# Activation halves split just before the down projection, and the first mixer weights split ahead into a shared buffer family

A Trainium2 kernel in Tile, reviewed for correctness before it was run.

## The reference

~~~python
import jax
import jax.numpy as jnp
from jax import lax
import numpy as np
D_MODEL = 1024
BATCH = 1
SEQ = 512
DEPTH = 1
HEAD_DIM = 64
ATTN_WIDTH = D_MODEL // 2
N_ATTN_HEADS = ATTN_WIDTH // HEAD_DIM
N_KV_HEADS = 2
KV_WIDTH = N_KV_HEADS * HEAD_DIM
WINDOW = 128
BLOCK = 128
ROPE_THETA = 500000.0
ROTARY_DIM = HEAD_DIM // 4
POOL_WINDOWS = (2, 4, 8, 16)
N_POOL_GROUPS = len(POOL_WINDOWS)
POOL_WIDTH = D_MODEL // 2
POOL_GROUP_WIDTH = POOL_WIDTH // N_POOL_GROUPS
MIX_WIDTH = ATTN_WIDTH + POOL_WIDTH
IN_WIDTH = ATTN_WIDTH + 2 * KV_WIDTH + POOL_WIDTH
D_FF = 2816
EPS = 1e-6
kernel_name = 'hybrid_window_gqa_multiscale_pool_macaron'
def rms_norm(x, g):
    xf = x.astype(jnp.float32)
    y = xf * lax.rsqrt(jnp.mean(xf * xf, axis=-1, keepdims=True) + EPS)
    return (y * g.astype(jnp.float32)).astype(x.dtype)
def swiglu(x, w_gate, w_up, w_down):
    return (jax.nn.silu(x @ w_gate) * (x @ w_up)) @ w_down
def rope_tables(positions):
    inv_freq = ROPE_THETA ** (-jnp.arange(0, ROTARY_DIM, 2, dtype=jnp.float32) / ROTARY_DIM)
    ang = positions.astype(jnp.float32)[:, None] * inv_freq[None, :]
    emb = jnp.concatenate([ang, ang], axis=-1)
    return jnp.cos(emb)[None, :, None, :], jnp.sin(emb)[None, :, None, :]
def apply_partial_rope(t, cos, sin):
    tf = t.astype(jnp.float32)
    rot, rest = tf[..., :ROTARY_DIM], tf[..., ROTARY_DIM:]
    half = ROTARY_DIM // 2
    rot_half = jnp.concatenate([-rot[..., half:], rot[..., :half]], axis=-1)
    rot = rot * cos + rot_half * sin
    return jnp.concatenate([rot, rest], axis=-1).astype(t.dtype)
def window_attention(q, k, v, sink):
    B, S, H, D = q.shape
    nb = S // BLOCK
    G = H // N_KV_HEADS
    qb = q.reshape(B, nb, BLOCK, N_KV_HEADS, G, D)
    def bands(t):
        tp = jnp.pad(t, ((0, 0), (BLOCK, BLOCK), (0, 0), (0, 0)))
        tb = tp.reshape(B, nb + 2, BLOCK, N_KV_HEADS, D)
        return jnp.concatenate([tb[:, :-2], tb[:, 1:-1], tb[:, 2:]], axis=2)
    kb, vb = bands(k), bands(v)
    scores = jnp.einsum('bnqkgd,bnskd->bnkgqs', qb, kb,
                        preferred_element_type=jnp.float32) * (D ** -0.5)
    qpos = jnp.arange(nb)[:, None] * BLOCK + jnp.arange(BLOCK)[None, :]
    kpos = jnp.arange(nb)[:, None] * BLOCK + jnp.arange(3 * BLOCK)[None, :] - BLOCK
    dist = qpos[:, :, None] - kpos[:, None, :]
    valid = (jnp.abs(dist) <= WINDOW) & (kpos[:, None, :] >= 0) & (kpos[:, None, :] < S)
    scores = jnp.where(valid[None, :, None, None], scores, -1e30)
    sink_l = sink.astype(jnp.float32).reshape(N_KV_HEADS, G)[None, None, :, :, None, None]
    m = jnp.maximum(jnp.max(scores, axis=-1, keepdims=True), sink_l)
    p = jnp.exp(scores - m)
    denom = jnp.sum(p, axis=-1, keepdims=True) + jnp.exp(sink_l - m)
    p = (p / denom).astype(v.dtype)
    out = jnp.einsum('bnkgqs,bnskd->bnqkgd', p, vb)
    return out.reshape(B, S, H * D)
def multiscale_pool(u, w_pool, pool_scale):
    B, S, _ = u.shape
    uf = u.astype(jnp.float32)
    csum = jnp.concatenate([jnp.zeros((B, 1, POOL_WIDTH), jnp.float32),
                            jnp.cumsum(uf, axis=1)], axis=1)
    t = jnp.arange(S)
    means = []
    for gi, w in enumerate(POOL_WINDOWS):
        cg = csum[..., gi * POOL_GROUP_WIDTH:(gi + 1) * POOL_GROUP_WIDTH]
        half = w // 2
        def win_mean(lo, hi):
            a = jnp.clip(lo, 0, S)
            b = jnp.clip(hi + 1, 0, S)
            s = jnp.take(cg, b, axis=1) - jnp.take(cg, a, axis=1)
            return s / (b - a).astype(jnp.float32)[None, :, None]
        means.append(0.5 * (win_mean(t - half, t + half - 1) + win_mean(t - half + 1, t + half)))
    mean = jnp.concatenate(means, axis=-1)
    d = (mean - uf).reshape(B, S, N_POOL_GROUPS, POOL_GROUP_WIDTH)
    y = jnp.einsum('bsgc,gcd->bsgd', d, w_pool.astype(jnp.float32)).reshape(B, S, POOL_WIDTH)
    return (y * pool_scale.astype(jnp.float32)).astype(u.dtype)
def setup_inputs(seed: int = 0) -> dict:
    key = jax.random.key(seed)
    ks = jax.random.split(key, 18)
    f32 = jnp.float32
    L = DEPTH
    def nrm(k, shape, scale):
        return jax.random.normal(k, shape, f32) * scale
    def gain(k, shape, s=0.05):
        return 1.0 + s * jax.random.normal(k, shape, f32)
    return {
        'x': nrm(ks[0], (BATCH, SEQ, D_MODEL), 1.0),
        'ffn1_norm': gain(ks[1], (L, D_MODEL)),
        'ffn1_w_gate': nrm(ks[2], (L, D_MODEL, D_FF), D_MODEL ** -0.5),
        'ffn1_w_up': nrm(ks[3], (L, D_MODEL, D_FF), D_MODEL ** -0.5),
        'ffn1_w_down': nrm(ks[4], (L, D_FF, D_MODEL), D_FF ** -0.5),
        'mix_norm': gain(ks[5], (L, D_MODEL)),
        'w_in': nrm(ks[6], (L, D_MODEL, IN_WIDTH), D_MODEL ** -0.5),
        'sink_logits': nrm(ks[7], (L, N_ATTN_HEADS), 0.5),
        'pool_w': nrm(ks[8], (L, N_POOL_GROUPS, POOL_GROUP_WIDTH, POOL_GROUP_WIDTH), POOL_GROUP_WIDTH ** -0.5),
        'pool_scale': gain(ks[9], (L, POOL_WIDTH), 0.1),
        'w_out': nrm(ks[10], (L, MIX_WIDTH, D_MODEL), MIX_WIDTH ** -0.5),
        'ffn2_norm': gain(ks[11], (L, D_MODEL)),
        'ffn2_w_gate': nrm(ks[12], (L, D_MODEL, D_FF), D_MODEL ** -0.5),
        'ffn2_w_up': nrm(ks[13], (L, D_MODEL, D_FF), D_MODEL ** -0.5),
        'ffn2_w_down': nrm(ks[14], (L, D_FF, D_MODEL), D_FF ** -0.5),
        'final_norm': gain(ks[15], (D_MODEL,)),
    }
def reference(x, ffn1_norm, ffn1_w_gate, ffn1_w_up, ffn1_w_down, mix_norm, w_in,
              sink_logits, pool_w, pool_scale, w_out, ffn2_norm, ffn2_w_gate,
              ffn2_w_up, ffn2_w_down, final_norm):
    B, S, _ = x.shape
    positions = jnp.arange(S, dtype=jnp.int32)
    cos, sin = rope_tables(positions)
    h = x
    for l in range(DEPTH):
        h = h + 0.5 * swiglu(rms_norm(h, ffn1_norm[l]), ffn1_w_gate[l], ffn1_w_up[l], ffn1_w_down[l])
        u = rms_norm(h, mix_norm[l]) @ w_in[l]
        q, k, v, pc = jnp.split(u, [ATTN_WIDTH, ATTN_WIDTH + KV_WIDTH, ATTN_WIDTH + 2 * KV_WIDTH], axis=-1)
        q = apply_partial_rope(q.reshape(B, S, N_ATTN_HEADS, HEAD_DIM), cos, sin)
        k = apply_partial_rope(k.reshape(B, S, N_KV_HEADS, HEAD_DIM), cos, sin)
        v = v.reshape(B, S, N_KV_HEADS, HEAD_DIM)
        a = window_attention(q, k, v, sink_logits[l])
        p = multiscale_pool(pc, pool_w[l], pool_scale[l])
        h = h + jnp.concatenate([a, p], axis=-1) @ w_out[l]
        h = h + 0.5 * swiglu(rms_norm(h, ffn2_norm[l]), ffn2_w_gate[l], ffn2_w_up[l], ffn2_w_down[l])
    return rms_norm(h, final_norm)
_drawn_inputs = setup_inputs
def setup_inputs(seed=0):
    import zlib
    import numpy as np
    out = dict(_drawn_inputs(seed))
    spreads = {}
    factors = {'sink_logits': 64.0, 'ffn2_norm': 3.277}
    for name, (base, spread) in spreads.items():
        noise = np.random.default_rng([zlib.crc32(name.encode()), seed]).standard_normal(out[name].shape)
        drawn = base * np.exp(spread * noise) if base else spread * noise
        out[name] = jnp.asarray(drawn.astype(out[name].dtype))
    for name, factor in factors.items():
        out[name] = (out[name] * factor).astype(out[name].dtype)
    return out
~~~

## The kernel before

This version passed the check below.

~~~python
from contextlib import ExitStack
import concourse.bass as bass
import concourse.tile as tile
from concourse import mybir
from concourse.masks import make_identity
from concourse._compat import with_exitstack
F32 = mybir.dt.float32
F32R = mybir.dt.float32r
AF = mybir.ActivationFunctionType
ALU = mybir.AluOpType
P = 128
D = 1024
S = 512
DFF = 2816
KD = D // P
NF = DFF // P
NT = S // P
HD = 64
NH = 8
EPS = 1e-6
NEG = -1e30
F0 = 3
WARM = 10
AFTER = 11
EARLY = 12
LAG = 4
WIN_POOL = (0, 1, 3, 5)
WOUT_POOL = (0, 3, 6)
POOL_W = (2, 4, 8, 16)
PAD = 8
@with_exitstack
def encoder_layer(ctx: ExitStack, tc: tile.TileContext, xT, w1h, w1gu, w1d, win, wout, w2h, w2gu, w2d,
                  gains, gfin, sinks, poolw, pscale, cosT, sinT, edges, out):
    nc = tc.nc
    base = ctx.enter_context(tc.tile_pool(name="base", bufs=1))
    wts = ctx.enter_context(tc.tile_pool(name="wts", bufs=2))
    psp = ctx.enter_context(tc.tile_pool(name="psp", bufs=8, space=bass.MemoryType.PSUM))
    small = base.tile([P, 96], F32, name="small")
    def cut(a, n):
        return small[:, a:a + n]
    def bank():
        return psp.tile([P, S], F32, name="ps", tag="ps")
    units = [(w1h, i) for i in range(KD // 2)] + [(w1gu, i) for i in range(NF - F0)]
    units += [(w1d, i) for i in range(NF // 2)] + [(win, i) for i in range(5)]
    units += [(wout, i) for i in range(4)] + [(w2h, i) for i in range(KD // 2)]
    units += [(w2gu, i) for i in range(NF - F0)] + [(w2d, i) for i in range(NF // 2)]
    stream = {"asked": 0, "raw": None, "ready": []}
    early = {}
    def load(i, between=None):
        src, j = units[i]
        n = src.shape[-1] // 2
        if i in early:
            return early.pop(i)
        raw = wts.tile([P, 2048], F32, name="raw", tag="raw", bufs=2)
        if i == 0:
            for q in range(4):
                between(q)
                queue = nc.sync if q else nc.scalar
                queue.dma_start(raw[:, q * n // 2:(q + 1) * n // 2], src[j][:, q * n // 2:(q + 1) * n // 2])
        else:
            nc.sync.dma_start(raw[:, :2 * n], src[j])
        return raw, n
    def split_next():
        i, half = stream["asked"] // 2, stream["asked"] % 2
        if i == len(units):
            return
        if half == 0 and i:
            stream["raw"] = load(i)
        raw, n = stream["raw"]
        src = raw[:, half * n:(half + 1) * n]
        spare = stream.get("spare")
        if spare:
            wh, wl = spare.pop(0)
        else:
            wh = wts.tile([P, 1024], F32R, name="wh", tag="wh", bufs=4)[:, :n]
            wl = wts.tile([P, 1024], F32R, name="wl", tag="wl", bufs=4)[:, :n]
        m = n // 2 if stream["asked"] == 0 else n
        on_pool = WIN_POOL if units[i][0] is win else WOUT_POOL if units[i][0] is wout else ()
        sub = nc.gpsimd if 2 * units[i][1] + half in on_pool else nc.vector
        for c in range(0, n, m):
            nc.scalar.copy(wh[:, c:c + m], src[:, c:c + m])
            sub.tensor_tensor(wl[:, c:c + m], src[:, c:c + m], wh[:, c:c + m].bitcast(F32),
                              op=ALU.subtract)
        stream["asked"] += 1
        stream["ready"].append((wh, wl))
    def weights(ahead=2):
        while len(stream["ready"]) <= ahead and stream["asked"] < 2 * len(units):
            split_next()
        return stream["ready"].pop(0)
    def keep_awake(ps, n):
        for _ in range(n):
            nc.tensor.matmul(ps[:, 0:P], lhsT=ones, rhs=ones, start=True, stop=True)
    def mm3(ps, ah, al, bh, bl, start, stop):
        nc.tensor.matmul(ps, lhsT=ah, rhs=bh, start=start, stop=False)
        nc.tensor.matmul(ps, lhsT=ah, rhs=bl, start=False, stop=False)
        nc.tensor.matmul(ps, lhsT=al, rhs=bh, start=False, stop=stop)
    ones = base.tile([P, P], F32, name="ones")
    h = base.tile([P, KD, S], F32, name="h", tag="h")
    gain = cut(8, 24).rearrange("p (n k) -> p n k", n=3)
    def xload(*ks):
        for k in ks:
            nc.sync.dma_start(h[:, k, :], xT[:, k, :])
    def start(q):
        if q == 0:
            nc.gpsimd.dma_start(gain, gains)
        xload(*((0,), (1,), (2,), (3,))[q])
    stream["raw"] = load(0, start)
    nc.vector.memset(ones, 1.0)
    warm = cut(0, 1)
    nc.scalar.copy(warm, ones[:, 0:1])
    ps = bank()
    keep_awake(ps, WARM)
    early[1] = load(1)
    xload(4, 5, 6, 7)
    sink = cut(32, 8).rearrange("p (n k) -> p n k", n=1)
    nc.gpsimd.dma_start(sink[:, 0, :], sinks)
    psc = cut(40, 4)
    nc.gpsimd.dma_start(psc, pscale)
    ident = base.tile([P, P], F32, name="ident")
    make_identity(nc, ident)
    epsb = cut(48, 1)
    nc.vector.memset(epsb, EPS)
    acc = base.tile([P, S], F32, name="acc")
    rstd = base.tile([P, S], F32, name="rstd")
    rtmp = base.tile([P, S], F32, name="rtmp")
    xh = base.tile([P, KD, S], F32R, name="xh", tag="xh")
    xl = base.tile([P, KD, S], F32R, name="xl", tag="xl")
    def norm_in(n, k, xh, xl):
        g = gain[:, n, k:k + 1]
        nc.scalar.activation(xh[:, k, :], h[:, k, :], AF.Copy, scale=g)
        nc.vector.scalar_tensor_tensor(xl[:, k, :], h[:, k, :], g, xh[:, k, :].bitcast(F32),
                                       op0=ALU.mult, op1=ALU.subtract)
        if n:
            squares(k)
    def squares(k):
        if k == 0:
            nc.scalar.activation(acc, h[:, k, :], AF.Square)
        else:
            sq = base.tile([P, S], F32, name="sq", tag="u", bufs=2)
            nc.scalar.activation(sq, h[:, k, :], AF.Square)
            nc.gpsimd.tensor_tensor(acc, acc, sq, op=ALU.add)
    nst = cut(56, 12).rearrange("p (n k) -> p n k", n=3)
    def newton(r, v, b):
        nc.vector.reciprocal(r, b)
        nc.vector.tensor_tensor(b, r, r, op=ALU.mult)
        nc.vector.tensor_tensor(b, b, v, op=ALU.mult)
        nc.vector.tensor_scalar(b, b, -0.5, 1.5, op0=ALU.mult, op1=ALU.add)
        nc.vector.tensor_tensor(r, r, b, op=ALU.mult)
    def norm_sums():
        ps = bank()
        for t in range(NT):
            nc.tensor.matmul(ps[:, t:t + 1], lhsT=acc[:, t * P:(t + 1) * P], rhs=ones[:, 0:1],
                             start=True, stop=True)
        r, v, b = (nst[:, j, :] for j in range(3))
        nc.scalar.activation(b, ps[:, 0:NT], AF.Sqrt, scale=1.0 / D, bias=epsb)
        nc.vector.tensor_scalar(v, ps[:, 0:NT], 1.0 / D, EPS, op0=ALU.mult, op1=ALU.add)
        newton(r, v, b)
        for t in range(NT):
            nc.vector.tensor_scalar(rtmp[:, t * P:(t + 1) * P], ident, r[:, t:t + 1], None, op0=ALU.mult)
        return ps
    def norm_spread(ps):
        nc.tensor.matmul(ps, lhsT=ones, rhs=rtmp, start=True, stop=True)
        nc.scalar.copy(rstd, ps)
    def gate_up(xh, xl, act, tmp, after_first, before=None, each=None):
        def glu(f, pg, pu):
            t1 = tmp.tile([P, S], F32, name="t1", tag="t1", bufs=2)
            t2 = tmp.tile([P, S], F32, name="t2", tag="t2", bufs=2)
            nc.vector.tensor_tensor(t1, pg, rstd, op=ALU.mult)
            nc.scalar.activation(t2, t1, AF.Sigmoid)
            nc.gpsimd.tensor_tensor(t2, t2, t1, op=ALU.mult)
            nc.vector.tensor_tensor(t1, pu, t2, op=ALU.mult)
            nc.gpsimd.tensor_tensor(t1, t1, rstd, op=ALU.mult)
            ah, al = act(f)
            nc.scalar.copy(ah, t1)
            nc.gpsimd.tensor_tensor(al, t1, ah.bitcast(F32), op=ALU.subtract)
        banks = [bank() for _ in range(2 * F0)]
        for k in range(KD):
            wh, wl = weights(1 if k else 0)
            if before is not None:
                before(k)
            cols = [(i, slice(i * P, (i + 1) * P)) for i in range(2 * F0)]
            x, y = xh[:, k, :], xl[:, k, :]
            if k == 0:
                for i, c in cols:
                    nc.tensor.matmul(banks[i], lhsT=wh[:, c], rhs=x, start=True, stop=False)
                for i, c in cols:
                    nc.tensor.matmul(banks[i], lhsT=wh[:, c], rhs=y, start=False, stop=False)
                for i, c in cols:
                    nc.tensor.matmul(banks[i], lhsT=wl[:, c], rhs=x, start=False, stop=False)
            else:
                for i, c in cols:
                    mm3(banks[i], wh[:, c], wl[:, c], x, y, False, k == KD - 1)
        after = after_first()
        for f in range(F0, NF):
            pb = []
            for u in range(2):
                wh, wl = weights()
                ps = bank()
                for k in range(KD):
                    c = slice(k * P, (k + 1) * P)
                    mm3(ps, wh[:, c], wl[:, c], xh[:, k, :], xl[:, k, :], k == 0, k == KD - 1)
                    if f == F0 and u == 0 and k == 4:
                        norm_spread(after)
                        for j in range(F0):
                            glu(j, banks[j], banks[F0 + j])
                pb.append(ps)
            glu(f, pb[0], pb[1])
            if each is not None:
                each(f)
    def down(act, tokens_first, finish):
        banks = [bank() for _ in range(8)]
        def one(i, k, wh, wl, last):
            ah, al = act(k)
            if tokens_first:
                t, c = slice((i // 2) * P, (i // 2 + 1) * P), slice((i % 2) * 512, (i % 2 + 1) * 512)
                mm3(banks[i], ah[:, t], al[:, t], wh[:, c], wl[:, c], k == 0, last)
            else:
                c = slice(i * P, (i + 1) * P)
                mm3(banks[i], wh[:, c], wl[:, c], ah, al, k == 0, last)
        kept, hold = [], 4 if tokens_first else 2
        for k in range(NF):
            if tokens_first and stream["asked"] == 2 * len(units) - 2:
                w2 = base.tile([P, 4, 1024], F32R, name="w2", tag="xl")
                stream["spare"] = [(w2[:, 0, :], w2[:, 1, :]), (w2[:, 2, :], w2[:, 3, :])]
            wh, wl = weights()
            if k < NF - hold:
                for i in range(8):
                    one(i, k, wh, wl, False)
            else:
                kept.append((k, wh, wl))
        for i in range(8):
            for k, wh, wl in kept:
                one(i, k, wh, wl, k == NF - 1)
            finish(i, banks[i])
    with tc.tile_pool(name="ffn1", bufs=1) as fp:
        a1h = fp.tile([P, NF, S], F32R, name="a1h")
        a1l = fp.tile([P, NF, S], F32R, name="a1l")
        def first_norm(k):
            norm_in(0, k, xh, xl)
            if k >= LAG:
                squares(k - LAG)
        def first_sums():
            for k in range(KD - LAG, KD):
                squares(k)
            return norm_sums()
        gate_up(xh, xl, lambda f: (a1h[:, f, :], a1l[:, f, :]), fp, first_sums,
                before=first_norm)
        yh = base.tile([P, KD, S], F32R, name="yh", tag="xh")
        yl = base.tile([P, KD, S], F32R, name="yl", tag="xl")
        def finish1(i, ps):
            nc.vector.scalar_tensor_tensor(h[:, i, :], ps, 0.5, h[:, i, :], op0=ALU.mult, op1=ALU.add)
            norm_in(1, i, yh, yl)
        down(lambda f: (a1h[:, f, :], a1l[:, f, :]), False, finish1)
    def weave(main, fill):
        done = 0
        for i, step in enumerate(main):
            step()
            while done < len(fill) and done * len(main) < (i + 1) * len(fill):
                fill[done]()
                done += 1
        for step in fill[done:]:
            step()
    with tc.tile_pool(name="mix", bufs=1) as mp:
        cr = mp.tile([P, S], F32, name="cr")
        sr = mp.tile([P, S], F32, name="sr")
        nc.scalar.dma_start(cr, cosT)
        nc.scalar.dma_start(sr, sinT)
        edge = mp.tile([P, 128], F32, name="edge")[:, :30]
        nc.scalar.dma_start(edge, edges)
        pw = base.tile([P, 4, P], F32, name="pw", tag="u", bufs=2)
        nc.scalar.dma_start(pw, poolw)
        pwh = mp.tile([P, 4, P], F32R, name="pwh")
        pwl = mp.tile([P, 4, P], F32R, name="pwl")
        nc.gpsimd.tensor_copy(pwh, pw)
        nc.gpsimd.tensor_tensor(pwl, pw, pwh.bitcast(F32), op=ALU.subtract)
        mask = mp.tile([P, 3, P], F32, name="mask")
        nc.gpsimd.memset(mask, 0.0)
        nc.gpsimd.affine_select(mask[:, 0, :], mask[:, 0, :], [[1, P]], ALU.is_ge, -NEG, base=0,
                                channel_multiplier=-1)
        nc.gpsimd.affine_select(mask[:, 2, :], mask[:, 2, :], [[-1, P]], ALU.is_ge, -NEG, base=0,
                                channel_multiplier=1)
        nc.gpsimd.tensor_scalar(sink[:, 0, :], sink[:, 0, :], -1.0, 1.0, op0=ALU.mult, op1=ALU.mult)
        rows = [slice(0, HD), slice(HD, P)]
        kk = mp.tile([P, 2, S], F32R, name="kk")
        kl = mp.tile([P, 2, S], F32R, name="kl")
        vv = mp.tile([P, NT, 2, P], F32R, name="vv")
        vz = mp.tile([P, NT, 2, P], F32R, name="vz")
        for t in (kl, vz):
            nc.gpsimd.memset(t.bitcast(F32), 0.0)
        qq = mp.tile([P, NH, S], F32R, name="qq")
        ath, atl = qq[:, 0:4, :], qq[:, 4:8, :]
        swap = [i + 8 if i < 8 else i - 8 if i < 16 else i for i in range(32)]
        def rope(ps, rot):
            u = base.tile([P, S], F32, name="u", tag="u", bufs=2)
            nc.vector.stream_shuffle(rot, ps, swap)
            nc.vector.tensor_tensor(u, ps, cr, op=ALU.mult)
            nc.vector.tensor_tensor(rot, rot, sr, op=ALU.mult)
            nc.vector.tensor_tensor(u, u, rot, op=ALU.add)
            return u
        def project(box):
            def step(k):
                if k == 0:
                    box.update(w=weights(), ps=bank())
                c = slice(k * P, (k + 1) * P)
                wh, wl = box["w"]
                mm3(box["ps"], wh[:, c], wl[:, c], yh[:, k, :], yl[:, k, :], k == 0, k == KD - 1)
            return [lambda k=k: step(k) for k in range(KD)]
        bk, bv = {}, {}
        weave(project(bk), project(bv))
        bq = [{} for _ in range(4)]
        def keys():
            u = rope(bk["ps"], rtmp)
            for g in range(2):
                r, o = rows[g], rows[1 - g]
                nc.scalar.copy(kk[r, g, :], u[r, :])
                nc.vector.tensor_tensor(kl[r, g, :], u[r, :], kk[r, g, :].bitcast(F32), op=ALU.subtract)
                nc.scalar.copy(kk[o, g, :], u[r, :])
        def queries(i):
            u = rope(bq[i]["ps"], rtmp)
            for g in range(2):
                r, o = rows[g], rows[1 - g]
                t = qq[:, 4 * g + i, :]
                nc.scalar.activation(t[r, :], u[r, :], AF.Copy, scale=-HD ** -0.5)
                nc.vector.scalar_tensor_tensor(t[o, :], u[r, :], -HD ** -0.5, t[r, :].bitcast(F32),
                                               op0=ALU.mult, op1=ALU.subtract)
        def values():
            ps = bank()
            for b in range(NT):
                nc.tensor.transpose(ps[:, b * P:(b + 1) * P], vT[:, b * P:(b + 1) * P], ident)
            pv4 = ps.rearrange("p (b c) -> p b c", b=NT)
            for g in range(2):
                r, o = rows[g], rows[1 - g]
                nc.scalar.copy(vv[:, :, g, r], pv4[:, :, r])
                nc.vector.tensor_copy(vz[:, :, g, r], vv[:, :, g, r].bitcast(F32))
                nc.vector.tensor_tensor(vv[:, :, g, o], pv4[:, :, r], vv[:, :, g, r].bitcast(F32),
                                        op=ALU.subtract)
        pdh = mp.tile([P, 4, S], F32R, name="pdh")
        pdl = mp.tile([P, 4, S], F32R, name="pdl")
        later = []
        def pool_means(gi, ps):
            w = POOL_W[gi]
            half = w // 2
            e0 = 2 * (half - 1)
            uu = mp.tile([P, S + 128], F32, name="uu", tag="pl", bufs=3)[:, :S + 2 * PAD]
            n = S + 2 * PAD
            nc.gpsimd.memset(uu[:, :PAD], 0.0)
            nc.gpsimd.memset(uu[:, n - PAD:], 0.0)
            nc.vector.tensor_tensor(uu[:, PAD:PAD + S], ps, rstd, op=ALU.mult)
            box = {"cur": uu}
            def widen(step):
                m = n - 2 * step + 1
                cur = box["cur"]
                nxt = mp.tile([P, S + 128], F32, name="s1", tag="s1", bufs=2)
                nc.gpsimd.tensor_tensor(nxt[:, :m], cur[:, :m], cur[:, step:step + m], op=ALU.add)
                box["cur"] = nxt
            def scale():
                cur, o = box["cur"], PAD - half
                for a, e in ((o, e0), (o + S + 1 - half, e0 + half)):
                    nc.gpsimd.tensor_tensor(cur[:, a:a + half], cur[:, a:a + half], edge[:, e:e + half],
                                            op=ALU.mult)
                box["dd"] = mp.tile([P, S], F32, name="dd", tag="ph", bufs=3)
                nc.gpsimd.tensor_tensor(box["dd"], cur[:, o:o + S], cur[:, o + 1:o + 1 + S], op=ALU.add)
            def less_token():
                nc.vector.scalar_tensor_tensor(box["dd"], box["dd"], 0.5 / w, uu[:, PAD:PAD + S],
                                               op0=ALU.mult, op1=ALU.subtract)
            def halves():
                nc.scalar.copy(pdh[:, gi, :], box["dd"])
                nc.vector.tensor_tensor(pdl[:, gi, :], box["dd"], pdh[:, gi, :].bitcast(F32),
                                        op=ALU.subtract)
            wait = [lambda: None]
            steps = []
            while 1 << len(steps) < w:
                steps.append(lambda step=1 << len(steps): widen(step))
            later.append(steps + [scale] + (AFTER - len(steps)) * wait + [less_token, halves])
        def pool_linear(gi):
            while later[3 - gi]:
                later[3 - gi].pop(0)()
            pp = bank()
            mm3(pp, pwh[:, gi, :], pwl[:, gi, :], pdh[:, gi, :], pdl[:, gi, :], True, True)
            c = psc[:, gi:gi + 1]
            nc.scalar.activation(pdh[:, gi, :], pp, AF.Copy, scale=c)
            nc.vector.scalar_tensor_tensor(pdl[:, gi, :], pp, c, pdh[:, gi, :].bitcast(F32),
                                           op0=ALU.mult, op1=ALU.subtract)
        pc = [{} for _ in range(4)]
        def projected(gi):
            steps = project(pc[gi])
            last = steps.pop()
            return steps + [lambda: (last(), pool_means(gi, pc[gi]["ps"]))]
        def eased(step):
            def both():
                step()
                for queue in [q for q in later if q]:
                    queue.pop(0)()
            return both
        weave(project(pc[3]), [])
        spread = norm_sums()
        q0 = project(bq[0])
        weave(q0[:4], [])
        norm_spread(spread)
        nc.vector.tensor_tensor(cr, cr, rstd, op=ALU.mult)
        nc.vector.tensor_tensor(sr, sr, rstd, op=ALU.mult)
        keys()
        pool_means(3, pc[3]["ps"])
        vT = mp.tile([P, 4, 4 * P], F32, name="vT", tag="sc", bufs=4).rearrange("p i c -> p (i c)")[:, :S]
        nc.vector.tensor_tensor(vT, bv["ps"], rstd, op=ALU.mult)
        weave([eased(f) for f in q0[4:]], [])
        queries(0)
        weave([eased(f) for f in projected(2)], [])
        values()
        for i in (1, 2, 3):
            weave([eased(f) for f in project(bq[i])], [])
            queries(i)
        last_pools = projected(1) + projected(0)
        weave([eased(f) for f in last_pools[:EARLY]], [])
        def blocks(n):
            return max(0, n - 1), min(NT, n + 2)
        def softmax(n, out):
            lo, hi = blocks(n)
            w = (hi - lo) * P
            mk = mask.rearrange("p b c -> p (b c)")[:, (lo - n + 1) * P:(hi - n + 1) * P]
            qs = slice(n * P, (n + 1) * P)
            ks = slice(lo * P, hi * P)
            def scores(g, i):
                hs = slice(4 * g, 4 * g + 4)
                if i == 0:
                    sc = mp.tile([P, 4, 4 * P], F32, name="sc", tag="sc", bufs=4)
                    st = mp.tile([P, 2, 4], F32, name="st", tag="st", bufs=4)
                    nc.gpsimd.tensor_copy(sc[:, :, w], sink[:, 0, hs])
                    out[g] = sc, st
                sc, st = out[g]
                ps = bank()
                if n == 0 and g == 0 and i >= 2:
                    keep_awake(ps, 6)
                q = qq[:, 4 * g + i, qs]
                nc.tensor.matmul(ps[:, :w], lhsT=q, rhs=kk[:, g, ks], start=True, stop=False)
                nc.tensor.matmul(ps[:, :w], lhsT=q, rhs=kl[:, g, ks], start=False, stop=True)
                nc.vector.tensor_tensor_reduce(out=sc[:, i, :w], in0=ps[:, :w], in1=mk, scale=1.0,
                                               scalar=sink[:, 0, 4 * g + i:4 * g + i + 1], op0=ALU.add, op1=ALU.min,
                                               accum_out=st[:, 0, i:i + 1])
                nc.scalar.activation(sc[:, i, :w + 1], sc[:, i, :w + 1], AF.Exp, scale=-1.0,
                                     bias=st[:, 0, i:i + 1], accum_out=st[:, 1, i:i + 1])
            def normalise(g):
                sc, st = out[g]
                nc.vector.reciprocal(st[:, 0, :], st[:, 1, :])
                for j in range(4):
                    nc.gpsimd.tensor_scalar(sc[:, j, :w], sc[:, j, :w], st[:, 0, j:j + 1], 1.0,
                                            op0=ALU.mult, op1=ALU.mult)
            return [[lambda g=g, i=i: scores(g, i) for i in range(4)] for g in range(2)], \
                [lambda g=g: normalise(g) for g in range(2)]
        def weighted(n, sc):
            lo, hi = blocks(n)
            todo = [(g, b) for g in range(2) for b in range(lo, hi)]
            po, pt = {}, {}
            qs = slice(n * P, (n + 1) * P)
            a = {}
            def turn(x):
                g, b = todo[x]
                ps = bank()
                for i in range(4):
                    nc.tensor.transpose(ps[:, i * P:(i + 1) * P],
                                        sc[g][0][:, i, (b - lo) * P:(b - lo + 1) * P], ident)
                ph = mp.tile([P, S], F32R, name="ph", tag="ph", bufs=3)
                pl = mp.tile([P, S], F32R, name="pl", tag="pl", bufs=3)
                nc.scalar.copy(ph, ps)
                nc.vector.tensor_tensor(pl, ps, ph.bitcast(F32), op=ALU.subtract)
                pt[x] = ph, pl
            def product(x):
                g, b = todo[x]
                ph, pl = pt[x]
                if b == lo:
                    po[g] = bank()
                    if n == 0 and g == 0:
                        keep_awake(po[g], 6)
                nc.tensor.matmul(po[g], lhsT=vv[:, b, g, :], rhs=ph, start=b == lo, stop=False)
                nc.tensor.matmul(po[g], lhsT=vz[:, b, g, :], rhs=pl, start=False, stop=b == hi - 1)
                if b == hi - 1:
                    r, o = rows[g], rows[1 - g]
                    a[0] = (rtmp, acc)[n % 2]
                    nc.scalar.copy(a[0][r, :], po[g][o, :])
                    nc.vector.tensor_tensor(a[0][r, :], po[g][r, :], a[0][r, :], op=ALU.add)
                    if g == 1:
                        a4 = a[0].rearrange("p (i q) -> p i q", i=4)
                        nc.scalar.copy(ath[:, :, qs], a4)
                        nc.vector.tensor_tensor(atl[:, :, qs], a4, ath[:, :, qs].bitcast(F32),
                                                op=ALU.subtract)
            steps = []
            for x in range(len(todo) + 2):
                if x < len(todo):
                    steps.append(lambda x=x: turn(x))
                if x >= 2:
                    steps.append(lambda x=x: product(x - 2))
            return steps
        ws = {}
        def project_out(d, bh, bl, finish):
            def step(i):
                if i == 0:
                    if d % 2 == 0:
                        ws[0] = weights()
                    ws[1] = bank()
                wh, wl = ws[0]
                c = slice((d % 2) * 512 + i * P, (d % 2) * 512 + (i + 1) * P)
                mm3(ws[1], wh[:, c], wl[:, c], bh[:, i, :], bl[:, i, :], i == 0, i == 3)
                if i == 3:
                    finish(d, ws[1])
            return [lambda i=i: step(i) for i in range(4)]
        def add(d, ps):
            nc.vector.tensor_tensor(h[:, d, :], ps, h[:, d, :], op=ALU.add)
        sc = [{} for _ in range(NT)]
        su = [softmax(n, sc[n]) for n in range(NT)]
        wu = [weighted(n, sc[n]) for n in range(NT)]
        def S_(n, g):
            steps = list(su[n][0][g])
            before = su[n][1][0] if g else su[n - 1][1][1] if n else None
            if before:
                steps.insert(2, before)
            return steps
        lin = [lambda gi=gi: pool_linear(gi) for gi in (3, 2, 1, 0)]
        po = sum((project_out(d, pdh, pdl, add) for d in range(KD)), [])
        fill = last_pools[EARLY:] + lin + po
        plan = (
            (S_(0, 0), 1), (S_(0, 1), 1), (S_(1, 0), 1), (S_(1, 1), 1), (wu[0], 2), (S_(2, 0), 1), (S_(2, 1), 1),
            (wu[1], 2), (S_(3, 0), 4), (S_(3, 1), 6), ([su[3][1][1]] + wu[2], 8), (wu[3], 7))
        at = 0
        for main, n in plan:
            weave([eased(f) for f in main], [eased(f) for f in fill[at:at + n]])
            at += n
        weave(fill[at:], [])
        zh = base.tile([P, KD, S], F32R, name="zh", tag="xh")
        zl = base.tile([P, KD, S], F32R, name="zl", tag="xl")
        def finish_attn(d, ps):
            add(d, ps)
            norm_in(2, d, zh, zl)
        for d in range(KD):
            weave(project_out(d, ath, atl, finish_attn), [])
    with tc.tile_pool(name="ffn2", bufs=1) as fp:
        FB = NF - 4
        a2h = fp.tile([P, FB, S], F32R, name="a2h")
        a2l = fp.tile([P, FB, S], F32R, name="a2l")
        hT = fp.tile([P, NT, D], F32, name="hT")
        late = []
        def after_first():
            spread = norm_sums()
            return spread
        def turn_h(f):
            if f <= F0:
                return
            if f - F0 - 1 < 2 * NT:
                t, half = (f - F0 - 1) // 2, (f - F0 - 1) % 2
                ps = bank()
                for x in range(4):
                    nc.tensor.transpose(ps[:, x * P:(x + 1) * P],
                                        h[:, 4 * half + x, t * P:(t + 1) * P], ident)
                nc.scalar.copy(hT[:, t, half * 512:(half + 1) * 512], ps)
            elif not late:
                late.append(base.tile([P, 2, 4, S], F32R, name="late", tag="h"))
        def act2(f):
            if f < FB:
                return a2h[:, f, :], a2l[:, f, :]
            return late[0][:, 0, f - FB, :], late[0][:, 1, f - FB, :]
        gate_up(zh, zl, act2, fp, after_first, each=turn_h)
        gf = base.tile([P, D], F32, name="gf", tag="xh")
        nc.scalar.dma_start(gf, gfin)
        ss = fp.tile([P, NT, 3], F32, name="ss")
        st = fp.tile([P, NT, 4], F32, name="st")
        def finish2(i, ps):
            t, half = i // 2, i % 2
            c = slice(half * 512, (half + 1) * 512)
            x = hT[:, t, c]
            mean = st[:, t, 0:1]
            sq = fp.tile([P, S], F32, name="sq", tag="t1", bufs=2)
            m = 256 if i == 7 else 512
            for a in range(0, 512, m):
                b = slice(a, a + m)
                part = ss[:, t, half + a // 256:half + a // 256 + 1]
                nc.vector.scalar_tensor_tensor(x[:, b], ps[:, b], 0.5, x[:, b], op0=ALU.mult, op1=ALU.add)
                nc.scalar.activation(sq[:, b], x[:, b], AF.Square, accum_out=part)
                if half == 0:
                    nc.vector.tensor_scalar(mean, part, 1.0 / D, EPS, op0=ALU.mult, op1=ALU.add)
                elif a + m < 512:
                    nc.vector.scalar_tensor_tensor(mean, part, 1.0 / D, mean, op0=ALU.mult, op1=ALU.add)
            nc.gpsimd.tensor_tensor(x, x, gf[:, c], op=ALU.mult)
            if half == 0 and t:
                last_norm(t - 1, 1)
            if i == 7:
                last_norm(t, 2)
        def last_norm(t, last):
            part = ss[:, t, last:last + 1]
            mean, v, r, b = (st[:, t, j:j + 1] for j in range(4))
            nc.scalar.activation(b, part, AF.Sqrt, scale=1.0 / D, bias=mean)
            nc.vector.tensor_scalar(v, part, 1.0 / D, mean, op0=ALU.mult, op1=ALU.add)
            nc.vector.reciprocal(r, b)
            nc.vector.tensor_scalar(b, r, r, v, op0=ALU.mult, op1=ALU.mult)
            nc.vector.tensor_scalar(b, b, -0.5, 1.5, op0=ALU.mult, op1=ALU.add)
            for c, eng in ((slice(0, 512), nc.scalar), (slice(512, D), nc.sync)):
                nc.vector.tensor_scalar(hT[:, t, c], hT[:, t, c], r, b, op0=ALU.mult, op1=ALU.mult)
                eng.dma_start(out[t * P:(t + 1) * P, c], hT[:, t, c])
        down(act2, True, finish2)
def _arrange(inputs):
    import numpy as np
    f = lambda a: np.ascontiguousarray(a, dtype=a.dtype)
    def gate_up(g, u):
        g = g.reshape(KD, P, NF, P)
        u = u.reshape(KD, P, NF, P)
        head = np.stack([g[:, :, :F0], u[:, :, :F0]], axis=2).reshape(KD // 2, 2, P, 2 * F0 * P)
        head = head.transpose(0, 2, 1, 3).reshape(KD // 2, P, 4 * F0 * P)
        rest = np.stack([g[:, :, F0:], u[:, :, F0:]])
        rest = rest.transpose(3, 2, 0, 1, 4).reshape(NF - F0, P, 2048)
        return f(head), f(rest)
    def rows(w):
        n = w.shape[0] // (2 * P)
        return f(w.reshape(n, 2, P, 1024).transpose(0, 2, 1, 3).reshape(n, P, 2048))
    o = {}
    o["xT"] = f(inputs["x"][0].T.reshape(KD, P, S).transpose(1, 0, 2))
    o["w1h"], o["w1gu"] = gate_up(inputs["ffn1_w_gate"][0], inputs["ffn1_w_up"][0])
    o["w1d"] = rows(inputs["ffn1_w_down"][0])
    win = inputs["w_in"][0]
    tiles = [win[:, 512:640], win[:, 640:768]]
    p = [win[:, 768 + i * P:768 + (i + 1) * P] for i in range(4)]
    q = [np.concatenate([win[:, i * HD:(i + 1) * HD], win[:, (4 + i) * HD:(5 + i) * HD]], axis=1)
         for i in range(4)]
    tiles += [p[3], q[0], p[2], q[1], q[2], q[3], p[1], p[0]]
    tl = np.stack(tiles).reshape(5, 2, KD, P, P)
    o["win"] = f(tl.transpose(0, 3, 1, 2, 4).reshape(5, P, 2048))
    wo = inputs["w_out"][0]
    att = [np.concatenate([wo[i * HD:(i + 1) * HD], wo[(4 + i) * HD:(5 + i) * HD]]) for i in range(4)]
    wo = np.concatenate([wo[512:]] + att).reshape(2, 4, P, 2, 4, P)
    o["wout"] = f(wo.transpose(0, 3, 2, 4, 1, 5).reshape(4, P, 2048))
    o["w2h"], o["w2gu"] = gate_up(inputs["ffn2_w_gate"][0], inputs["ffn2_w_up"][0])
    o["w2d"] = rows(inputs["ffn2_w_down"][0])
    gains = np.stack([inputs["ffn1_norm"][0], inputs["mix_norm"][0], inputs["ffn2_norm"][0]])
    o["gains"] = f(gains.reshape(3, KD, P).transpose(2, 0, 1))
    o["gfin"] = f(np.broadcast_to(inputs["final_norm"][None, :], (P, D)))
    o["sinks"] = f(np.broadcast_to(inputs["sink_logits"], (P, NH)))
    o["poolw"] = f(inputs["pool_w"][0].transpose(1, 0, 2))
    o["pscale"] = f(inputs["pool_scale"][0].reshape(4, P).T)
    rot = HD // 4
    inv = np.float32(500000.0) ** (-np.arange(0, rot, 2, dtype=np.float32) / np.float32(rot))
    ang = np.arange(S, dtype=np.float32)[None, :] * inv.astype(np.float32)[:, None]
    cosT = np.ones((P, S), np.float32)
    sinT = np.zeros((P, S), np.float32)
    for b in (0, HD):
        for j in range(rot // 2):
            cosT[b + j] = cosT[b + j + 8] = np.cos(ang[j])
            sinT[b + j] = -np.sin(ang[j])
            sinT[b + j + 8] = np.sin(ang[j])
    o["cosT"], o["sinT"] = cosT, sinT
    e = []
    for w in POOL_W:
        half = w // 2
        e += [w / (t + half) for t in range(half)]
        e += [w / (S - t + half) for t in range(S + 1 - half, S + 1)]
    o["edges"] = f(np.broadcast_to(np.array(e, np.float32), (P, 30)))
    return o
_INS = ["xT", "w1h", "w1gu", "w1d", "win", "wout", "w2h", "w2gu", "w2d", "gains", "gfin", "sinks", "poolw", "pscale",
        "cosT", "sinT", "edges"]
def kernel(**inputs):
    import numpy as np
    import concourse.bacc as bacc
    from concourse.bass_utils import run_bass_kernel_spmd
    o = _arrange({k: np.asarray(v) for k, v in inputs.items()})
    nc = bacc.Bacc("TRN2", target_bir_lowering=False, num_devices=1, dynamic_dma_scratch_size=4096)
    arrays, args = {}, []
    for name in _INS:
        a = o[name]
        arrays[f"in_{name}"] = a
        args.append(nc.dram_tensor(f"in_{name}", a.shape, mybir.dt.from_np(a.dtype), kind="ExternalInput").ap())
    args.append(nc.dram_tensor("out_0", (S, D), F32, kind="ExternalOutput").ap())
    with tile.TileContext(nc) as tc:
        encoder_layer(tc, *args)
    r = run_bass_kernel_spmd(nc, [arrays], core_ids=[0])
    return r.results[0]["out_0"].reshape(1, S, D)
~~~

## The change

The feed-forward activations are kept once in fp32, in `a1` and `a2`. They are split into high and low fp32r halves two steps before the down projection needs them, through small rotating `ah`/`al` tiles. The SBUF this frees lets the `sc` tag move to the `base` pool. There its four slots first hold the first two `win` units, which are split during the FFN1 down projection, then `vT` and the attention scores, and finally the transposed residual `hT`. This takes work off the start of the mixer and removes the special `late` storage for the last FFN2 activations.

~~~diff
--- before.py
+++ after.py
@@ -23,9 +23,10 @@
 WARM = 10
 AFTER = 11
 EARLY = 12
 LAG = 4
-WIN_POOL = (0, 1, 3, 5)
+WIN_POOL = (5,)
+FIRST_SPARE = 7
 WOUT_POOL = (0, 3, 6)
 POOL_W = (2, 4, 8, 16)
 PAD = 8
 @with_exitstack
@@ -44,8 +45,9 @@
     units += [(w1d, i) for i in range(NF // 2)] + [(win, i) for i in range(5)]
     units += [(wout, i) for i in range(4)] + [(w2h, i) for i in range(KD // 2)]
     units += [(w2gu, i) for i in range(NF - F0)] + [(w2d, i) for i in range(NF // 2)]
     stream = {"asked": 0, "raw": None, "ready": []}
+    beside = {}
     early = {}
     def load(i, between=None):
         src, j = units[i]
         n = src.shape[-1] // 2
@@ -63,8 +65,12 @@
     def split_next():
         i, half = stream["asked"] // 2, stream["asked"] % 2
         if i == len(units):
             return
+        if i in beside:
+            stream["asked"] += 1
+            stream["ready"].append(beside[i][half] + (False,))
+            return
         if half == 0 and i:
             stream["raw"] = load(i)
         raw, n = stream["raw"]
         src = raw[:, half * n:(half + 1) * n]
@@ -81,13 +87,22 @@
             nc.scalar.copy(wh[:, c:c + m], src[:, c:c + m])
             sub.tensor_tensor(wl[:, c:c + m], src[:, c:c + m], wh[:, c:c + m].bitcast(F32),
                               op=ALU.subtract)
         stream["asked"] += 1
-        stream["ready"].append((wh, wl))
+        stream["ready"].append((wh, wl, True))
     def weights(ahead=2):
-        while len(stream["ready"]) <= ahead and stream["asked"] < 2 * len(units):
+        while sum(p[2] for p in stream["ready"]) <= ahead and stream["asked"] < 2 * len(units):
             split_next()
-        return stream["ready"].pop(0)
+        return stream["ready"].pop(0)[:2]
+    def split_beside(i):
+        raw, n = load(i)
+        beside[i] = []
+        for half in range(2):
+            pair = base.tile([P, 2, 1024], F32R, name="pair", tag="sc", bufs=4)
+            src = raw[:, half * n:(half + 1) * n]
+            nc.scalar.copy(pair[:, 0, :], src)
+            nc.vector.tensor_tensor(pair[:, 1, :], src, pair[:, 0, :].bitcast(F32), op=ALU.subtract)
+            beside[i].append((pair[:, 0, :], pair[:, 1, :]))
     def keep_awake(ps, n):
         for _ in range(n):
             nc.tensor.matmul(ps[:, 0:P], lhsT=ones, rhs=ones, start=True, stop=True)
     def mm3(ps, ah, al, bh, bl, start, stop):
@@ -168,12 +183,9 @@
             nc.vector.tensor_tensor(t1, pg, rstd, op=ALU.mult)
             nc.scalar.activation(t2, t1, AF.Sigmoid)
             nc.gpsimd.tensor_tensor(t2, t2, t1, op=ALU.mult)
             nc.vector.tensor_tensor(t1, pu, t2, op=ALU.mult)
-            nc.gpsimd.tensor_tensor(t1, t1, rstd, op=ALU.mult)
-            ah, al = act(f)
-            nc.scalar.copy(ah, t1)
-            nc.gpsimd.tensor_tensor(al, t1, ah.bitcast(F32), op=ALU.subtract)
+            nc.gpsimd.tensor_tensor(act[:, f, :], t1, rstd, op=ALU.mult)
         banks = [bank() for _ in range(2 * F0)]
         for k in range(KD):
             wh, wl = weights(1 if k else 0)
             if before is not None:
@@ -206,12 +218,23 @@
                 pb.append(ps)
             glu(f, pb[0], pb[1])
             if each is not None:
                 each(f)
-    def down(act, tokens_first, finish):
+    def halves_of(act, tmp):
+        made = {}
+        def get(k):
+            if k < NF and k not in made:
+                ah = tmp.tile([P, S], F32R, name="ah", tag="ah", bufs=6)
+                al = tmp.tile([P, S], F32R, name="al", tag="al", bufs=6)
+                nc.scalar.copy(ah, act[:, k, :])
+                nc.gpsimd.tensor_tensor(al, act[:, k, :], ah.bitcast(F32), op=ALU.subtract)
+                made[k] = ah, al
+            return made.get(k)
+        return get
+    def down(halves, tokens_first, finish, each=None):
         banks = [bank() for _ in range(8)]
         def one(i, k, wh, wl, last):
-            ah, al = act(k)
+            ah, al = halves(k)
             if tokens_first:
                 t, c = slice((i // 2) * P, (i // 2 + 1) * P), slice((i % 2) * 512, (i % 2 + 1) * 512)
                 mm3(banks[i], ah[:, t], al[:, t], wh[:, c], wl[:, c], k == 0, last)
             else:
@@ -222,8 +245,11 @@
             if tokens_first and stream["asked"] == 2 * len(units) - 2:
                 w2 = base.tile([P, 4, 1024], F32R, name="w2", tag="xl")
                 stream["spare"] = [(w2[:, 0, :], w2[:, 1, :]), (w2[:, 2, :], w2[:, 3, :])]
             wh, wl = weights()
+            halves(k + 2)
+            if each is not None:
+                each(k)
             if k < NF - hold:
                 for i in range(8):
                     one(i, k, wh, wl, False)
             else:
@@ -232,26 +258,31 @@
             for k, wh, wl in kept:
                 one(i, k, wh, wl, k == NF - 1)
             finish(i, banks[i])
     with tc.tile_pool(name="ffn1", bufs=1) as fp:
-        a1h = fp.tile([P, NF, S], F32R, name="a1h")
-        a1l = fp.tile([P, NF, S], F32R, name="a1l")
+        a1 = fp.tile([P, NF, S], F32, name="a1")
+        halves1 = halves_of(a1, fp)
         def first_norm(k):
             norm_in(0, k, xh, xl)
             if k >= LAG:
                 squares(k - LAG)
         def first_sums():
             for k in range(KD - LAG, KD):
                 squares(k)
             return norm_sums()
-        gate_up(xh, xl, lambda f: (a1h[:, f, :], a1l[:, f, :]), fp, first_sums,
-                before=first_norm)
+        gate_up(xh, xl, a1, fp, first_sums, before=first_norm,
+                each=lambda f: f >= NF - 2 and halves1(f - NF + 2))
         yh = base.tile([P, KD, S], F32R, name="yh", tag="xh")
         yl = base.tile([P, KD, S], F32R, name="yl", tag="xl")
         def finish1(i, ps):
             nc.vector.scalar_tensor_tensor(h[:, i, :], ps, 0.5, h[:, i, :], op0=ALU.mult, op1=ALU.add)
             norm_in(1, i, yh, yl)
-        down(lambda f: (a1h[:, f, :], a1l[:, f, :]), False, finish1)
+        first_win = [u[0] is win for u in units].index(True)
+        waiting = [first_win, first_win + 1]
+        def ahead_of_turn(k):
+            if k >= FIRST_SPARE and waiting and stream["asked"] % 2 == 0:
+                split_beside(waiting.pop(0))
+        down(halves1, False, finish1, ahead_of_turn)
     def weave(main, fill):
         done = 0
         for i, step in enumerate(main):
             step()
@@ -400,9 +431,9 @@
         nc.vector.tensor_tensor(cr, cr, rstd, op=ALU.mult)
         nc.vector.tensor_tensor(sr, sr, rstd, op=ALU.mult)
         keys()
         pool_means(3, pc[3]["ps"])
-        vT = mp.tile([P, 4, 4 * P], F32, name="vT", tag="sc", bufs=4).rearrange("p i c -> p (i c)")[:, :S]
+        vT = base.tile([P, 4, 4 * P], F32, name="vT", tag="sc", bufs=4).rearrange("p i c -> p (i c)")[:, :S]
         nc.vector.tensor_tensor(vT, bv["ps"], rstd, op=ALU.mult)
         weave([eased(f) for f in q0[4:]], [])
         queries(0)
         weave([eased(f) for f in projected(2)], [])
@@ -422,9 +453,9 @@
             ks = slice(lo * P, hi * P)
             def scores(g, i):
                 hs = slice(4 * g, 4 * g + 4)
                 if i == 0:
-                    sc = mp.tile([P, 4, 4 * P], F32, name="sc", tag="sc", bufs=4)
+                    sc = base.tile([P, 4, 4 * P], F32, name="sc", tag="sc", bufs=4)
                     st = mp.tile([P, 2, 4], F32, name="st", tag="st", bufs=4)
                     nc.gpsimd.tensor_copy(sc[:, :, w], sink[:, 0, hs])
                     out[g] = sc, st
                 sc, st = out[g]
@@ -532,41 +563,36 @@
             norm_in(2, d, zh, zl)
         for d in range(KD):
             weave(project_out(d, ath, atl, finish_attn), [])
     with tc.tile_pool(name="ffn2", bufs=1) as fp:
-        FB = NF - 4
-        a2h = fp.tile([P, FB, S], F32R, name="a2h")
-        a2l = fp.tile([P, FB, S], F32R, name="a2l")
-        hT = fp.tile([P, NT, D], F32, name="hT")
-        late = []
+        a2 = fp.tile([P, NF, S], F32, name="a2")
+        halves2 = halves_of(a2, fp)
+        hT = [base.tile([P, 2, D], F32, name="hT", tag="sc", bufs=4) for _ in range(2)]
+        hT = [hT[t // 2][:, t % 2, :] for t in range(NT)]
         def after_first():
             spread = norm_sums()
             return spread
         def turn_h(f):
+            if f >= NF - 2:
+                halves2(f - NF + 2)
             if f <= F0:
                 return
             if f - F0 - 1 < 2 * NT:
                 t, half = (f - F0 - 1) // 2, (f - F0 - 1) % 2
                 ps = bank()
                 for x in range(4):
                     nc.tensor.transpose(ps[:, x * P:(x + 1) * P],
                                         h[:, 4 * half + x, t * P:(t + 1) * P], ident)
-                nc.scalar.copy(hT[:, t, half * 512:(half + 1) * 512], ps)
-            elif not late:
-                late.append(base.tile([P, 2, 4, S], F32R, name="late", tag="h"))
-        def act2(f):
-            if f < FB:
-                return a2h[:, f, :], a2l[:, f, :]
-            return late[0][:, 0, f - FB, :], late[0][:, 1, f - FB, :]
-        gate_up(zh, zl, act2, fp, after_first, each=turn_h)
+                nc.scalar.copy(hT[t][:, half * 512:(half + 1) * 512], ps)
+        gate_up(zh, zl, a2, fp, after_first, each=turn_h)
         gf = base.tile([P, D], F32, name="gf", tag="xh")
         nc.scalar.dma_start(gf, gfin)
         ss = fp.tile([P, NT, 3], F32, name="ss")
         st = fp.tile([P, NT, 4], F32, name="st")
         def finish2(i, ps):
             t, half = i // 2, i % 2
             c = slice(half * 512, (half + 1) * 512)
-            x = hT[:, t, c]
+            x = hT[t][:, c]
             mean = st[:, t, 0:1]
             sq = fp.tile([P, S], F32, name="sq", tag="t1", bufs=2)
             m = 256 if i == 7 else 512
             for a in range(0, 512, m):
@@ -591,11 +617,11 @@
             nc.vector.reciprocal(r, b)
             nc.vector.tensor_scalar(b, r, r, v, op0=ALU.mult, op1=ALU.mult)
             nc.vector.tensor_scalar(b, b, -0.5, 1.5, op0=ALU.mult, op1=ALU.add)
             for c, eng in ((slice(0, 512), nc.scalar), (slice(512, D), nc.sync)):
-                nc.vector.tensor_scalar(hT[:, t, c], hT[:, t, c], r, b, op0=ALU.mult, op1=ALU.mult)
-                eng.dma_start(out[t * P:(t + 1) * P, c], hT[:, t, c])
-        down(act2, True, finish2)
+                nc.vector.tensor_scalar(hT[t][:, c], hT[t][:, c], r, b, op0=ALU.mult, op1=ALU.mult)
+                eng.dma_start(out[t * P:(t + 1) * P, c], hT[t][:, c])
+        down(halves2, True, finish2)
 def _arrange(inputs):
     import numpy as np
     f = lambda a: np.ascontiguousarray(a, dtype=a.dtype)
     def gate_up(g, u):
~~~

## The check

The check is the build for the chip, then a run in the instruction-level simulator with its race detector on. The run must end, and the outputs must be finite and agree with the reference within bounds. The ways it can end:

A. it passes
B. a data race: two accesses to the same memory (SBUF, PSUM or DRAM) that nothing orders, a PSUM bank conflict among them
C. a semaphore race: a wait that different increments can meet, or an increment or clear that is not ordered with a wait and can change what the wait sees
D. deadlock or hang: instructions wait on each other for ever, whether the build finds the cycle, the simulator stops, or the run times out
E. NaN or inf turns up in an output or on the way
F. wrong values: finite, but they differ from the reference by more than the check allows
G. a read of memory that was never written or still holds another tile's data, or an access out of bounds
H. the build refuses the kernel: no space, an operand or instruction that the hardware rules do not allow, or a check of the builder such as low-precision accumulation
I. the chip stops the program with an error

## The review, before the run

**SBUF space, per partition.**
- `base` was 60800 bytes and gains 4 × 8192 for `sc`, giving 93568. `wts` stays at 49152.
- FFN1 now holds `a1` 45056, `t1`/`t2` 8192 and `ah`/`al` 2 × 6 × 2048 = 24576. The total is 220544.
- The mixer loses exactly the 32768 that `base` gained, so its total stays near 221.1 KB. That is the peak, and the earlier kernel already built with it.
- FFN2 equals FFN1 plus the tiny `ss` and `st`, still below the peak.
- All four users of `sc` (`pair`, `vT`, `sc`, `hT`) are 8192 bytes with `bufs=4`.

**Weight queue order.** This is the place that deserves the least trust.
- Halves 46 to 67 are `w1d`. After `weights()` at trip k, up to k=19, `asked` is 49+k.
- `ahead_of_turn` therefore fires at k=7 (`asked` 56, unit 34) and k=9 (`asked` 58, unit 35). In each case the preceding unit has been fully split.
- `split_beside` leaves `stream["raw"]` alone, and its `raw` tile is fully read before the next load.
- At k=20 `asked` is 68, which is unit 34. Four `beside` entries are appended, then unit 36 is loaded normally. No unit is skipped or loaded twice.
- The pop order is k, v, p3, q0, p2, and so on, which matches `_arrange`.
- `[:2]` strips the flag, and the spare path also appends a triple.

**`wh`/`wl` slots (4).**
- Entries flagged `False` do not count towards `ahead`.
- At k=21 the live tiles are kept 20, 21, 36.0 and 36.1, exactly four.
- 37.0 is first written at the first `weights()` of the mixer, after the kept loop has finished with 20. By q1 the queue is back to two regular entries after each pop.
- In FFN2, `stream["asked"] == 2 * len(units) - 2` is still met at k=18, since 134+18 = 152.

**`ah`/`al` slots (6).**
- `halves(k + 2)` creates tile k+2, which needs tile k−4 to be released.
- The last creation is 21, at k=19, and it needs tile 15. Tile 15 is used in its own trip and is not kept under either hold of 2 or 4.
- Tiles 0 and 1 are made after the glu of NF−2 and NF−1, long after `a1[:, 0]` and `a1[:, 1]` are written.
- `halves(22)` and beyond return `None`, and that value is never unpacked.

**`sc` slots (4).**
- The four pairs fill them.
- `vT` is first written after the key projection has read the first pair, so a slot is free although `q0[4:]` still needs the fourth.
- The first score tile comes after every pair is finished.
- The two `hT` tiles are first written in `turn_h`, after all weighted sums, and nothing later asks for this tag.
- Every slot wait points backwards in code order, so there is no cycle.

**Reads of unwritten or stale data.**
- Each pair is written whole before use.
- `turn_h` writes all eight `hT` halves for f=4 to 11, before `finish2` reads them.
- `hT = [hT[t // 2][:, t % 2, :] ...]` reads the old list before rebinding.
- `zl` is finished before `w2` takes its tag, and `zh` before `gf`, as before.

**Ordering.** Every new access goes through Tile tiles, so the semaphores for ACT copy, Pool or Vector subtract, and matmul are generated. The PSUM bank pattern is unchanged, and `split_beside` uses no bank.

**Types and operands.**
- Matmul operands are still written as `F32R` by engine instructions.
- Pool touches only SBUF.
- The bitcasts have the same form as existing ones.

**Numerics.** The fp32 product that used to sit in `t1` now sits in `a1`/`a2`, and the same copy and subtraction produce the halves. The `win` halves use the same formula. The values do not change.

No suspicion remains open. What risk is left lies in allocator padding and the slot bookkeeping.

A 93%, B 1%, C 0.5%, D 2%, E 0.5%, F 1%, G 0.5%, H 1%, I 0.5%

Forecast: A.

## The result

The version passed the check. It also gave the right result on a Trainium2 chip.

## Why

The build, the simulator run with its race detector, and a chip run all came out right. No earlier try and no run with a part left out is shown. The account below therefore rests on the code and on those passes. None of the altered versions described below was run.

**Weight order.** `w1d` supplies halves 46 to 67, and `asked` is 49+k after `weights()` at trip k of the first `down`, up to k=19.
- `split_beside` runs at k=7 (`asked` 56) and at k=9 (`asked` 58). It fills `beside` for units 34 and 35 and touches neither `asked` nor `stream["raw"]`.
- At k=20 `asked` is 68. The branch `if i in beside:` appends four entries and raises `asked` to 72. Unit 36 is then loaded the normal way.
- The mixer so pops k, v, p3, q0, p2, q1 in the order of `tiles` in `_arrange`.
- If that branch did not raise `asked`, the loop in `weights` would append unit 34's same half without end. If it raised `asked` by two, v's weights would be skipped and every later projection would take the wrong matrix.

**The four `wh`/`wl` slots.** `sum(p[2] for p in stream["ready"])` leaves out the entries taken from `beside`. The two `w2` spare entries at the end of FFN2 do count, though they hold no regular slot.
- At k=21 the regular tiles still needed are the two kept ones (halves 66 and 67) and both halves of unit 36, which makes four.
- The next regular tile, 37.0, is first written at the mixer's first `weights()`. In code that comes after the kept loop has read half 66.
- Plain `len` here would only have fetched less far ahead. The flag is for prefetch depth, not for correct values.

**The rotating `ah`/`al` tiles.** `halves(k + 2)` at trip k writes tile k+2, which with six slots needs tile k−4 free.
- The last such write is tile 21 at k=19, and tile 15 was read in full at trip 15.
- FFN2 is the tighter case, because it keeps 18 to 21 for the final loop. Those four fit.
- With three slots, the waiter would be the write of tile 21 at k=19. The holders would be the kept loop's matmuls on tile 18, later in code. In code order the last of them (i=7) comes after the i=0 matmul that reads tile 21. If PE keeps that order, that matmul waits for the write, the write waits for tile 18, and the wait closes on itself. The scheduler might instead move the tile 18 matmuls of the other banks ahead, which the evidence does not settle.

**The `sc` slots.** The tag moved to `base`, so one set of four 8192-byte slots serves every user.
- The four pairs fill it. `vT` needs only the k-projection's pair, which `weave(project(bk), project(bv))` reads earlier.
- Score tiles come after all projections that use a pair. The `hT` tiles are first written in `turn_h`, after every `wu` step.
- No user needs a slot whose last reader lies later in code.
- Leaving the score tiles in `mp` would have added 32768 bytes to a mixer near 221.1 KB. That exceeds the 224 KiB partition.

**Space elsewhere.** FFN1 comes to 220544 bytes: one fp32 `a1` (45056) plus twelve small tiles (24576) replaces two arrays of 45056, while `base` gains 32768 for `sc`.

**Other storage and numbers.**
- `turn_h` writes all eight `hT` halves for f=4 to 11, before `finish2` reads any.
- `late` is gone, so the `h` slot is no longer reused.
- The product formerly in `t1` is stored in fp32 and split by the same copy and subtraction, so the halves keep their meaning.
- Ordering between engines comes from Tile, since every new access goes through a pool tile.

The evidence does not settle how near the allocator is to its limit in padded bytes. It also does not show whether the change saves time.

## On a chip

A simulator pass leaves open real engine timing and the PSUM accumulation state that an earlier kernel left behind. The Trainium skill's page "PSUM — Partial Sum Buffer" says that state persists between kernels; by the code each accumulation group here opens with `start=True`, and the one chip run reported gave the right result.

## The review in hindsight

The forecast of A was right. The deciding step was the trip-by-trip count of the weight queue: "At k=21 the live tiles are kept 20, 21, 36.0 and 36.1, exactly four". With it went the finding that 37.0 is first written only after the kept loop. Those two closed the one place where the new flag could have asked for a slot that later code still held.

The `ah`/`al` count was equally firm, since it named the last creation at k=19 and the tile it displaces. The `sc` paragraph followed all four kinds of user through the shared slots in code order.

One detail can be put more exactly. "By q1 the queue is back to two regular entries after each pop" is true, but the queue is already at two after the pop for p2. This does not affect the conclusion.

## What to carry to other kernels

When a prefetch queue gains entries from a second storage, count the regular slots still needed at the trip where kept tiles and prefetched tiles overlap, and follow the queue index past the bypassed units. When full-size storage becomes a short rotating set, find the last tile written before a deferred loop and check that the tile it displaces is not among those the loop still reads. When one tag is shared across phases, list its users in order of first write and check that each needed slot's last reader comes earlier in code.
